# A change to a kernel

A Trainium2 kernel in raw Bass. Each change is traced through the code before it is run; then its result is given, and at the end why.

## The inputs

From the reference program:

~~~python
D_MODEL = 1024
BATCH = 1
SEQ = 512
DEPTH = 1
SB_HEADS = 8
SB_HEAD_DIM = 64
SB_BLOCK = 128
DN_HEADS = 4
DN_KEY_DIM = 128
DN_VALUE_DIM = 128
DN_CONV = 4
DN_CHUNK = 64
D_FF = 2816
N_MOD = 9
EPS = 1e-6
SB_W = SB_HEADS * SB_HEAD_DIM
DN_QK_W = DN_HEADS * DN_KEY_DIM
DN_V_W = DN_HEADS * DN_VALUE_DIM
IN_SPLITS = (SB_W, SB_W, SB_W, DN_QK_W, DN_QK_W, DN_V_W, DN_V_W, DN_HEADS, DN_HEADS, D_MODEL, D_MODEL)
IN_WIDTH = 3 * SB_W + 2 * DN_QK_W + 2 * DN_V_W + 2 * DN_HEADS + 2 * D_MODEL
kernel_name = "hybrid_stickbreak_gdn_macaron_adaln"
_drawn_inputs = setup_inputs
def setup_inputs(seed: int = 0) -> dict:
    key = jax.random.key(seed)
    ks = jax.random.split(key, 24)
    nrm = lambda k, shape, fan_in: jax.random.normal(k, shape, jnp.float32) * (fan_in ** -0.5)
    gain = lambda k, shape: 1.0 + 0.02 * jax.random.normal(k, shape, jnp.float32)
    dt = jnp.exp(jax.random.uniform(ks[14], (DEPTH, DN_HEADS), jnp.float32, np.log(1e-3), np.log(1e-1)))
    return {
        "x": jax.random.normal(ks[0], (BATCH, SEQ, D_MODEL), jnp.float32),
        "c": jax.random.normal(ks[1], (BATCH, D_MODEL), jnp.float32),
        "w_ada": nrm(ks[2], (DEPTH, D_MODEL, N_MOD * D_MODEL), D_MODEL),
        "b_ada": 0.02 * jax.random.normal(ks[3], (DEPTH, N_MOD * D_MODEL), jnp.float32),
        "g_ffn1": gain(ks[4], (DEPTH, D_MODEL)),
        "w_ffn1_in": nrm(ks[5], (DEPTH, D_MODEL, 2 * D_FF), D_MODEL),
        "w_ffn1_out": nrm(ks[6], (DEPTH, D_FF, D_MODEL), D_FF),
        "g_mix": gain(ks[7], (DEPTH, D_MODEL)),
        "w_in": nrm(ks[8], (DEPTH, D_MODEL, IN_WIDTH), D_MODEL),
        "g_q_sb": gain(ks[9], (DEPTH, SB_HEAD_DIM)),
        "g_k_sb": gain(ks[10], (DEPTH, SB_HEAD_DIM)),
        "w_conv": nrm(ks[11], (DEPTH, DN_CONV, 2 * DN_QK_W + DN_V_W), DN_CONV),
        "a_log": jnp.log(jax.random.uniform(ks[12], (DEPTH, DN_HEADS), jnp.float32, 1.0, 16.0)),
        "dt_bias": dt + jnp.log(-jnp.expm1(-dt)),
        "g_dn_out": gain(ks[13], (DEPTH, DN_VALUE_DIM)),
        "w_up_sb": nrm(ks[15], (DEPTH, SB_W, D_MODEL), SB_W),
        "w_up_dn": nrm(ks[16], (DEPTH, DN_V_W, D_MODEL), DN_V_W),
        "w_out": nrm(ks[17], (DEPTH, D_MODEL, D_MODEL), D_MODEL),
        "g_ffn2": gain(ks[18], (DEPTH, D_MODEL)),
        "w_ffn2_in": nrm(ks[19], (DEPTH, D_MODEL, 2 * D_FF), D_MODEL),
        "w_ffn2_out": nrm(ks[20], (DEPTH, D_FF, D_MODEL), D_FF),
    }
def setup_inputs(seed=0):
    import zlib
    import numpy as np
    out = dict(_drawn_inputs(seed))
    spreads = {}
    factors = {'g_ffn1': 6.603,
     'g_mix': 5.443,
     'g_q_sb': 32.003,
     'g_k_sb': 32.314,
     'g_dn_out': 24.198,
     'g_ffn2': 21.437}
    for name, (base, spread) in spreads.items():
        noise = np.random.default_rng([zlib.crc32(name.encode()), seed]).standard_normal(out[name].shape)
        drawn = base * np.exp(spread * noise) if base else spread * noise
        out[name] = __import__('jax').numpy.asarray(drawn.astype(out[name].dtype))
    for name, factor in factors.items():
        out[name] = (out[name] * factor).astype(out[name].dtype)
    return out
~~~

## The kernel

This version passes the check below. Parts that the changes do not touch are left out, as marked.

~~~python
from contextlib import ExitStack
import concourse.bass as bass
from concourse import mybir
P = 128
S = 512
D = 1024
KD = D // P
FF = 2816
KF = FF // P
HALF = KF // 2
SBH, SBD = 8, 64
DNH = 4
# ... lines 13 to 35 left out
MIXED = [("ba", 0)] + [m for h in range(4) for m in (("conv", 1 + h), ("conv", 9 + h))] \
    + [m for h in range(4) for m in (("conv", 5 + h), ("gate", h))] + [("z", h) for h in range(4)] \
    + [("gate", g) for g in range(4, 16)]
PAIR_0 = 2
# ... lines 40 to 48 stand in the diff
    return d + 3 if d <= 4 else d - 5 if d <= 8 else d - 1
def pair_unit(p, n):
    return PAIR_0 + 4 * p + n
def is_static(i):
    return isinstance(i, int)
def filler(step):
    class Fill:
        chunks, unit = 0, FILL_0
        def __call__(self, point):
            self.chunks += FILL[point]
            while self.unit < len(MIXED) and self.chunks >= KD:
                step(self.unit)
                self.unit, self.chunks = self.unit + 1, self.chunks - KD
        def rest(self):
            for m in range(self.unit, len(MIXED)):
                step(m)
    return Fill()
def laps(engine, count, lo=1, hi=1):
# ... lines 67 to 73 left out
def build(nc, x, c, w_ada, b_ada, g_ffn1, w_ffn1_in, w_ffn1_out, g_mix, w_in, g_q_sb, g_k_sb, w_conv,
# ... lines 75 to 84 left out
    with ExitStack() as ctx:
        def sb(name, shape, dt=f32, stack=ctx):
            return stack.enter_context(nc.sbuf_tensor(name, shape, dt))[tuple(slice(None) for _ in shape)]
        def sem(name):
            return ctx.enter_context(nc.semaphore(name))
# ... lines 90 to 93 left out
        ident, ones = sb("ident", [P, P]), sb("ones", [P, P])
# ... lines 95 to 113 left out
        with ExitStack() as s:
            vec_rows = sb("vec_rows", [96, P], stack=s)
            c_rows = sb("c_rows", [KD, P], stack=s)
            vec2_rows = sb("vec2_rows", [51, P], stack=s)
            x_nat = sb("x_nat", [P, NB, D], stack=s)
            ada_early = sb("ada_early", [P, EARLY, KD, PIECE], stack=s)
        with ExitStack() as s:
            g_hi, g_lo = sb("g_hi", [P, KF, S], f32r, stack=s), sb("g_lo", [P, KF, S], f32r, stack=s)
            with ExitStack() as t:
                ada_raw = sb("ada_raw", [P, 2, KD, P], stack=t)
            with ExitStack() as t:
                out_nat = sb("out_nat", [P, 2, NB, P], stack=t)
        with ExitStack() as s:
            ysb_hi, ysb_lo = sb("ysb_hi", [P, 4, S], f32r, stack=s), sb("ysb_lo", [P, 4, S], f32r, stack=s)
            with ExitStack() as t:
                small = {n: sb("dn_" + n, [P, NB, DNH], stack=t) for n in
                         ("beta", "neg_beta", "a", "abs", "exp", "log", "g", "gsum", "gexp", "glast", "kdec")}
                rate = sb("rate", [P, DNH], stack=t)
                conv = sb("conv", [P, 12, S], stack=t)
                with ExitStack() as v:
                    sb_T = sb("sb_T", [P, 8, S], stack=v)
                    v_nat = sb("v_nat", [P, NB, SBH * SBD], stack=v)
                    pad = sb("pad", [P, 2, TAPS - 1 + S], stack=v)
                    att_a, att_hi = sb("att_a", [P, 2, 1280], stack=v), sb("att_hi", [P, 2, 1280], f32r, stack=v)
                    ab_T = att_a[0:2 * DNH, 1, 0:S]
                    with ExitStack() as w:
                        v_T = sb("v_T", [P, 4, S], stack=w)
                    with ExitStack() as w:
                        att_lo = sb("att_lo", [P, 2, 1280], f32r, stack=w)
                with ExitStack() as v:
                    z_gate = sb("z_gate", [P, DNH, S], stack=v)
                    inv, inv_t, sys_t, link, prod = (sb("dn_" + n, [P, 2, DNH, P], stack=v) for n in
# ... lines 146 to 152 stand in the diff
                    with ExitStack() as w:
                        ydn_hi = sb("ydn_hi", [P, 4, S], f32r, stack=w)
                        ydn_lo = sb("ydn_lo", [P, 4, S], f32r, stack=w)
            with ExitStack() as t:
                m_hi, m_lo = sb("m_hi", [P, KD, S], f32r, stack=t), sb("m_lo", [P, KD, S], f32r, stack=t)
                sb("merge_gap", [P, 2 * KD * P], stack=t)
                gates = sb("gates", [P, 2, 2, S], stack=t)
# ... lines 160 to 162 left out
        region = [ctx.enter_context(nc.psum_tensor(f"region{r}", [P, 3 * S], f32)) for r in range(2)]
        tail = ctx.enter_context(nc.psum_tensor("tail", [P, 2 * S], f32))
        def bank(b):
            t, k = (region[b // 3], b % 3) if b < 6 else (tail, b - 6)
            return t[:, k * S:(k + 1) * S]
        def heads(ap):
# ... lines 169 to 174 stand in the diff
        ada_early_in = [sem(f"ada_early_in{q}") for q in range(EARLY)]
        ada_in = [sem(f"ada_in{k}") for k in range(2)]
        c_in, c_ps, early_step, early_ps, early_mod = (sem("c_in"), sem("c_ps"), sem("early_step"), sem("early_ps"),
                                                       sem("early_mod"))
# ... lines 179 to 210 left out
        nat_ps, nat_ready, nat_v_ready = sem("nat_ps"), sem("nat_ready"), sem("nat_v_ready")
        prep_ps, dec_raw, dec_exp, dec_masked, gexp_ready = (sem("prep_ps"), sem("dec_raw"), sem("dec_exp"),
                                                             sem("dec_masked"), sem("gexp_ready"))
        glast_ready, kdec_exp, sys_ready, att_ready = (sem("glast_ready"), sem("kdec_exp"), sem("sys_ready"),
# ... lines 215 to 220 stand in the diff
                                                                 sem("o_ready"), sem("ds_ps"), sem("state_ready"))
        on_sq, on_stat, on_root, on_rs, on_scaled, on_gated = (sem("on_sq"), sem("on_stat"), sem("on_root"),
                                                               sem("on_rs"), sem("on_scaled"), sem("on_gated"))
        ydn_hi_ready = sem("ydn_hi_ready")
# ... lines 225 to 321 left out
        def _(pool):
            steps = [0]
            def then(ins):
                steps[0] += 1
                ins.then_inc(mask_step, 1)
                pool.wait_ge(mask_step, steps[0])
            def triangle(t, base, sign, op):
                then(pool.memset(t, 1.0))
                return pool.affine_select(out=t, in_=t, compare_op=op, fill=0.0, base=base,
                                          pattern=[[sign, P]], channel_multiplier=-sign)
            triangle(ident[:, :], 0, 1, ALU.is_equal).then_inc(masks, 1)
# ... lines 333 to 336 left out
            then(pool.memset(mean_64[:, :], 1.0 / SBD))
# ... lines 338 to 350 left out
            sum_squares(0)
            sum_squares(1)
            pool.wait_ge(u_lo_ready, 2 * KD)
# ... lines 354 to 362 stand in the diff
                then(pool.affine_select(out=half, in_=half, compare_op=ALU.is_ge, fill=0.0, base=0,
# ... lines 364 to 382 stand in the diff
            def split_hi(phase, i, u):
                n = phase + 4 * i + u
                if is_static(i) and n >= UNITS:
# ... lines 386 to 390 left out
                act.activation(w_hi[:, slot % 2, 0:k, :], raw[:, slot, 0:k, :], ACT.Copy).then_inc(hi_ready, 1)
# ... lines 392 to 401 left out
            def ada_scale(piece, done, arrived):
                act.wait_ge(*arrived)
                for k in range(KD):
                    ins = act.activation(piece[:, k, :], piece[:, k, :], ACT.Copy, scale=cond[:, k:k + 1])
# ... lines 406 to 416 left out
            def ffn(f, phase):
                for i in laps(act, KF // 2):
                    for jj in range(2):
# ... lines 420 to 427 left out
                        act.activation(g_hi[:, ds(j, 1), :], work[:, 1:2, :], ACT.Copy).then_inc(g_hi_ready, 1)
# ... lines 429 to 435 left out
            for k in range(KD):
                act.wait_ge(x_ps, k + 1)
                act.activation(hT[:, k, :], bank(k % 4), ACT.Copy).then_inc(h_ready, 1)
# ... lines 439 to 442 left out
            act.activation(vec[:, :], bank(7)[:, 0:96], ACT.Copy).then_inc(vec_ready, 1)
            act.activation(vec2[:, :], bank(7)[:, 128:179], ACT.Copy).then_inc(vec_ready, 1)
# ... lines 445 to 459 left out
            def evacuate(p, unit, dst):
                act.wait_ge(unit_done, unit + 1)
                act.activation(dst, bank(6 + p % 2), ACT.Copy).then_inc(proj_ready, 1)
# ... lines 463 to 467 left out
            for n in range(12):
                split_hi(SB_IN, 0, n + 2)
                act.wait_ge(unit_done, SB_IN + n + 1)
                act.activation(sb_T[:, n, :] if n < 8 else v_T[:, n - 8, :], bank(6 + n % 2), ACT.Copy).then_inc(proj_ready, 1)
# ... lines 472 to 478 left out
            act.activation(neg_incl[:, :], incl[:, :], ACT.Copy, scale=-1.0).then_inc(tri_ready, 1)
            act.activation(hide[:, :], incl[:, :], ACT.Copy, scale=HIDDEN).then_inc(tri_ready, 1)
            act.activation(neg_ones[:, :], ones[:, :], ACT.Copy, scale=-1.0).then_inc(tri_ready, 1)
            act.activation(ident_r[:, :], ident[:, :], ACT.Copy).then_inc(tri_ready, 1)
            def mixed(m):
# ... lines 484 to 487 left out
                if kind == "ba":
                    act.activation(ab_T[:, :], b[0:2 * DNH, :], ACT.Copy).then_inc(proj_ready, 1)
                elif kind == "conv":
# ... lines 491 to 495 left out
                    act.activation(pad[:, n % 2, TAPS - 1:], b, ACT.Copy).then_inc(proj_ready, 1)
                elif kind == "z":
                    act.activation(z_gate[:, d, :], b, ACT.Copy).then_inc(proj_ready, 1)
                else:
                    if d:
                        act.wait_ge(gate_stored, 16 * d)
                    act.activation(rstd[:, :], b, ACT.Copy).then_inc(proj_ready, 1)
            mixed(0)
            for b in range(NB):
                act.wait_ge(vt_ps, b + 1)
                act.activation(v_nat[:, b, :], bank(4 + b % 2), ACT.Copy).then_inc(v_nat_ready, 1)
# ... lines 507 to 517 left out
            for p in range(SBH // 2):
                both = (2 * p, 2 * p + 1)
# ... lines 520 to 522 left out
                for h in both:
                    act.activation(att_a[:, h % 2, :], region[h % 2][:, 0:1280], ACT.Abs).then_inc(soft_step, 1)
# ... lines 525 to 531 left out
                for h in both:
                    act.wait_ge(keep_ready, h + 1)
                    act.activation(att_hi[:, h % 2, :], att_a[:, h % 2, :], ACT.Copy).then_inc(keep_hi, 1)
                mixed(pair_unit(p, 1))
                for h in both:
                    act.wait_ge(logw_ps, h + 1)
                    act.activation(att_a[:, h % 2, :], region[h % 2][:, 0:1280], ACT.Exp).then_inc(attw_ready, 1)
                mixed(pair_unit(p, 2))
                act.wait_ge(y_ps, p + 1)
                act.activation(ysb_hi[:, p, :], region[0][:, 0:S], ACT.Copy).then_inc(y_hi_ready, 1)
# ... lines 542 to 544 left out
            act.activation(small["gsum"], gsum, ACT.Copy).then_inc(gsum_act, 1)
# ... lines 546 to 557 left out
            for m in range(DNH):
                both = (2 * m, 2 * m + 1)
# ... lines 560 to 562 left out
                else:
                    fill("l2")
                for r in both:
# ... lines 566 to 568 left out
                    act.activation(flat(link, r % 2), bank(r % 4), ACT.Ln, bias=eps[:, 0:1]).then_inc(l2_root, 1)
                for r in both:
                    act.wait_ge(l2_root, 4 * m + r % 2 + 1)
                    rs = flat(link, r % 2)
                    act.activation(rs, rs, ACT.Exp, scale=-0.5).then_inc(l2_root, 1)
            fill("start")
            for q in range(NB):
                act.wait_ge(nat_ps, q + 1)
                act.activation(v_dn[:, q], heads(bank(4 + q % 2)), ACT.Copy).then_inc(nat_v_ready, 1)
            act.wait_ge(l2_ready, 8)
            for q in range(NB):
                act.wait_ge(nat_ps, NB + q + 1)
                act.activation(k_dn[:, q], heads(bank(2 * (q % 2))), ACT.Copy).then_inc(nat_ready, 1)
            act.wait_ge(proj_ready, 12 + FILL_0)
            act.activation(z_gate[:, :, :], z_gate[:, :, :], ACT.Silu).then_inc(z_silu, 1)
            for pair in range(NB // 2):
                both = (2 * pair, 2 * pair + 1)
                for b in both:
# ... lines 587 to 590 left out
                    act.wait_ge(prep_ps, b + 1)
                    act.activation(inv[:, e], heads(region[e][:, 0:S]), ACT.Exp).then_inc(gexp_ready, 1)
                    act.wait_ge(glast_ready, b + 1)
                    act.activation(small["kdec"][:, b], small["kdec"][:, b], ACT.Exp).then_inc(kdec_exp, 1)
# ... lines 595 to 608 stand in the diff
                            act.activation(flat(k_dn, b), bank(3 * b + 1), ACT.Ln, bias=eps[:, 0:1]).then_inc(on_root, 1)
                        for b in range(2):
                            act.wait_ge(on_root, b + 1)
# ... lines 612 to 618 stand in the diff
                    ins.then_inc(kexp_ready, 1)
                    act.wait_ge(kexp_ready, b + 1)
                    for h in range(DNH):
                        ins = act.activation(k_dn[:, b, h], k_dn[:, b, h], ACT.Copy,
                                             scale=small["kdec"][:, b, h:h + 1])
                    ins.then_inc(kdec_ready, 1)
                fill("solve")
                for b in both:
                    act.wait_ge(uw_ps, b + 1)
                    for h in range(DNH):
                        ins = act.activation(v_dn[:, b, h], region[b % 2][:, h * P:(h + 1) * P], ACT.Copy,
                                             scale=small["beta"][:, b, h:h + 1])
                    ins.then_inc(u_ready, 1)
                fill("solved")
                for b in both:
                    fill("step")
# ... lines 635 to 639 left out
                    act.activation(flat(v_dn, b), region[b % 2][:, 0:S], ACT.Square).then_inc(on_sq, 1)
                    act.activation(conv[:, 8:12, b * P:(b + 1) * P], heads(region[b % 2][:, 0:S]),
                                   ACT.Copy).then_inc(o_ready, 1)
            fill("last")
# ... lines 644 to 647 left out
            for h in range(DNH):
                act.activation(ydn_hi[:, h, :], conv[:, 8 + h, :], ACT.Copy).then_inc(ydn_hi_ready, 1)
# ... lines 650 to 654 left out
            for i in range(2):
                for oo in range(4):
# ... lines 657 to 661 left out
                    act.activation(m_hi[:, ds(o, 1), :], ssq[:, :].unsqueeze(1), ACT.Copy).then_inc(m_hi_ready, 1)
# ... lines 663 to 687 left out
        def _(dve):
            def split_lo(phase, i, u):
# ... lines 690 to 694 left out
                dve.tensor_tensor(w_lo[:, slot % 2, 0:k, :], raw[:, slot, 0:k, :],
                                  w_hi[:, slot % 2, 0:k, :].bitcast(f32), ALU.subtract).then_inc(lo_ready, 1)
# ... lines 697 to 712 left out
            def columns(col, b, cols, tmp, biased, step0):
                n, steps = cols // P, [step0]
                def then(ins):
                    steps[0] = steps[0] + 1
                    ins.then_inc(mod_step, 1)
                    dve.wait_ge(mod_step, steps[0])
# ... lines 719 to 727 left out
            def newton(dst, b, tmp, done, n):
                dve.scalar_tensor_tensor(tmp, bank(b), EPS, dst, ALU.add, ALU.mult).then_inc(done, 1)
                dve.wait_ge(done, 3 * n + 1)
                dve.scalar_tensor_tensor(tmp, tmp, -0.5, dst, ALU.mult, ALU.mult).then_inc(done, 1)
                dve.wait_ge(done, 3 * n + 2)
                dve.scalar_tensor_tensor(dst, tmp, 1.5, dst, ALU.add, ALU.mult).then_inc(done, 1)
# ... lines 734 to 737 left out
            def norm(s):
# ... lines 739 to 743 left out
                dve.scalar_tensor_tensor(scale_col[:, s, :], mod[:, SC[s] * KD:SC[s] * KD + KD], 1.0, gain,
                                         ALU.add, ALU.mult).then_inc(cols_ready, 1)
# ... lines 746 to 748 left out
                def low(k):
                    dve.wait_ge(u_hi_ready, KD * s + k + 1)
                    dve.scalar_tensor_tensor(u_lo[:, k, :], work[:, k % 2, :],
                                             mod[:, SH[s] * KD + k:SH[s] * KD + k + 1], u_hi[:, k, :].bitcast(f32),
                                             ALU.add, ALU.subtract).then_inc(u_lo_ready, 1)
                for k in range(KD):
# ... lines 755 to 757 left out
                    dve.scalar_tensor_tensor(work[:, k % 2, :], hT[:, k, :], scale_col[:, s, k:k + 1], rstd[:, :],
                                             ALU.mult, ALU.mult).then_inc(normed_ready, 1)
                low(KD - 2)
                low(KD - 1)
            def gate_columns(s, factor):
                dve.wait_ge(mod_ready, (GT[s] * KD + KD - LATE) // 4)
                dve.tensor_scalar(gate_col[:, s, :], mod[:, GT[s] * KD:GT[s] * KD + KD], factor, None,
                                  ALU.mult).then_inc(cols_ready, 1)
# ... lines 766 to 771 left out
            def ffn_in(f, phase):
                for i in laps(dve, KF // 2):
                    for jj in range(2):
# ... lines 775 to 784 left out
                        dve.tensor_tensor(g_lo[:, ds(j, 1), :], work[:, 1:2, :], g_hi[:, ds(j, 1), :].bitcast(f32),
                                          ALU.subtract).then_inc(g_lo_ready, 1)
# ... lines 787 to 830 left out
            dve.tensor_scalar(qk_gain[:, 0:1], vec2[:, 49:50], SBD ** -0.5, None, ALU.mult).then_inc(gain_ready, 1)
            dve.tensor_copy(qk_gain[:, 1:2], vec2[:, 50:51]).then_inc(gain_ready, 1)
            dve.wait_ge(gain_ready, 2)
            for n in range(12):
                split_lo(SB_IN, 0, n + 2)
                if 2 <= n < 10:
# ... lines 837 to 840 left out
                    dve.scalar_tensor_tensor(sb_T[:, r, :], sb_T[:, r, :], qk_gain[:, r % 2:r % 2 + 1],
                                             rs[:, :], ALU.mult, ALU.mult).then_inc(qk_ready, 1)
# ... lines 843 to 869 left out
            dve.scalar_tensor_tensor(small["abs"], small["a"], -1.0, small["a"], ALU.mult, ALU.max).then_inc(gate_dve, 1)
            dve.tensor_scalar(small["neg_beta"], small["beta"], -1.0, None, ALU.mult).then_inc(gate_dve, 1)
# ... lines 872 to 888 left out
            for p in range(SBH // 2):
# ... lines 890 to 898 left out
                dve.tensor_tensor(ysb_lo[:, p, :], region[0][:, 0:S], ysb_hi[:, p, :].bitcast(f32), ALU.subtract)\
# ... lines 900 to 903 left out
            tmp = prod[:, 0].rearrange("p h e -> p (h e)")
            for m in range(DNH):
                if m < DNH - 1:
                    mixed(Z_0 + 1 + m)
                else:
                    fill("l2")
                for r in (2 * m, 2 * m + 1):
                    rs, cc = flat(link, r % 2), L2[r]
                    dve.wait_ge(l2_root, 4 * m + r % 2 + 3)
                    newton(rs, r % 4, tmp, l2_rs, r)
                    dve.scalar_tensor_tensor(conv[:, cc, :], conv[:, cc, :], float(P) ** -0.5 if cc < 4 else 1.0,
                                             rs, ALU.mult, ALU.mult).then_inc(l2_ready, 1)
            fill("start")
            def output_norm(b):
# ... lines 918 to 921 left out
                dve.scalar_tensor_tensor(o_b, o_b, vec2[:, 48:49], k_dn[:, b], ALU.mult, ALU.mult)\
# ... lines 923 to 925 left out
                dve.tensor_tensor(o_b, o_b, z_gate[:, :, b * P:(b + 1) * P], ALU.mult).then_inc(on_gated, 1)
            for pair in range(NB // 2):
                both = (2 * pair, 2 * pair + 1)
                for b in both:
                    e = b % 2
                    gsums = heads(region[e][:, 0:S])
                    dec = heads(work[:, e, :])
                    dve.wait_ge(prep_ps, b + 1)
                    dve.wait_ge(gsum_act, 2)
                    for h in range(DNH):
                        ins = dve.tensor_scalar(dec[:, h], gsums[:, h], small["gsum"][:, b, h:h + 1], 0.0,
                                                ALU.subtract, ALU.min)
                    ins.then_inc(dec_raw, 1)
                    dve.wait_ge(gexp_ready, b + 1)
                    dve.tensor_tensor(small["kdec"][:, b], gsums[:, :, P - 1], small["gsum"][:, b], ALU.subtract)
                    dve.tensor_copy(small["glast"][:, b], inv[:, e, :, P - 1]).then_inc(glast_ready, 1)
                    queries = conv[:, 0:4, b * P:(b + 1) * P]
                    dve.tensor_tensor(queries, queries, inv[:, e], ALU.mult)
                    dve.wait_ge(dec_masked, b + 1)
                    dve.tensor_tensor(att_t[:, e], heads(region[e][:, 2 * S:3 * S]), dec, ALU.mult)\
                        .then_inc(att_ready, 1)
                    for h in range(DNH):
                        ins = dve.scalar_tensor_tensor(sys_t[:, e, h], region[e][:, S + h * P:S + (h + 1) * P],
                                                       small["beta"][:, b, h:h + 1], dec[:, h], ALU.mult, ALU.mult)
# ... lines 950 to 973 stand in the diff
                    dve.tensor_copy(w_t[:, b % 2], heads(region[b % 2][:, S:2 * S])).then_inc(w_ready, 1)
                fill("solved")
                for b in both:
                    e = b % 2
                    if b == 0:
                        dve.wait_ge(u_ready, 1)
                        dve.tensor_copy(v_new, v_dn[:, 0]).then_inc(v_new_ready, 1)
                        fill("step")
                        dve.wait_ge(ds_ps, 1)
                        dve.tensor_copy(state, heads(region[e][:, S:2 * S])).then_inc(state_ready, 1)
# ... lines 984 to 986 left out
                    for h in range(DNH):
                        ins = dve.scalar_tensor_tensor(v_new[:, h], region[e][:, 2 * S + h * P:2 * S + (h + 1) * P],
                                                       small["neg_beta"][:, b, h:h + 1], v_dn[:, b, h],
                                                       ALU.mult, ALU.add)
                    ins.then_inc(v_new_ready, 1)
                    fill("step")
                    if b == NB - 1:
                        output_norm(b - 1)
                    if b < NB - 1:
                        dve.wait_ge(ds_ps, b + 1)
                        dve.wait_ge(state_ready, b)
                        for h in range(DNH):
                            ins = dve.scalar_tensor_tensor(state[:, h], state[:, h], small["glast"][:, b, h:h + 1],
                                                           region[e][:, S + h * P:S + (h + 1) * P],
                                                           ALU.mult, ALU.add)
                        ins.then_inc(state_ready, 1)
            fill("last")
            output_norm(NB - 1)
            fill.rest()
            for h in range(DNH):
                dve.wait_ge(ydn_hi_ready, h + 1)
                dve.tensor_tensor(ydn_lo[:, h, :], conv[:, 8 + h, :], ydn_hi[:, h, :].bitcast(f32),
                                  ALU.subtract).then_inc(branch_lo, 1)
            dve.wait_ge(gate_stored, 16 * 2 * KD)
            with dve.Fori(0, 2) as i:
                for oo in range(4):
# ... lines 1013 to 1017 left out
                    dve.tensor_tensor(ssq[:, :], gates[:, e, 0, :], bank(2 * e), ALU.mult).then_inc(part_ready, 1)
                    dve.tensor_tensor(rstd[:, :], gates[:, e, 1, :], bank(2 * e + 1), ALU.mult).then_inc(part_ready, 1)
# ... lines 1020 to 1022 left out
                    dve.tensor_tensor(m_lo[:, ds(o, 1), :], ssq[:, :].unsqueeze(1), m_hi[:, ds(o, 1), :].bitcast(f32),
                                      ALU.subtract).then_inc(branch_lo, 1)
# ... lines 1025 to 1033 left out
        def _(pe):
# ... lines 1035 to 1102 left out
            pe.transpose(bank(6)[:, 0:KD], c_rows[:, :], ident[0:KD, 0:KD]).then_inc(c_ps, 1)
# ... lines 1104 to 1113 left out
            pe.transpose(bank(7)[:, 128:179], vec2_rows[:, :], ident[0:51, 0:51]).then_inc(vec_ps, 1)
# ... lines 1115 to 1190 left out
            for p in range(SBH // 2):
                both = (2 * p, 2 * p + 1)
# ... lines 1193 to 1210 left out
            def fill(point, chunks=None):
                for _ in range(FILL[point] if chunks is None else chunks):
                    m, k = FILL_0 + done[0] // KD, done[0] % KD
                    if m < len(MIXED):
                        mixed(m, k, k + 1)
                        done[0] += 1
# ... lines 1217 to 1233 left out
            for q in range(NB):
                if q >= 2:
                    pe.wait_ge(nat_v_ready, q - 1)
                for h in range(DNH):
                    ins = pe.transpose(bank(4 + q % 2)[:, h * P:(h + 1) * P], conv[:, 8 + h, q * P:(q + 1) * P],
                                       ident[:, :])
                ins.then_inc(nat_ps, 1)
            pe.wait_ge(l2_ready, 8)
            for q in range(NB):
                if q >= 2:
                    pe.wait_ge(nat_ready, q - 1)
                for h in range(DNH):
                    ins = pe.transpose(bank(2 * (q % 2))[:, h * P:(h + 1) * P], conv[:, 4 + h, q * P:(q + 1) * P],
                                       ident[:, :])
# ... lines 1248 to 1254 left out
            for pair in range(NB // 2):
                both = (2 * pair, 2 * pair + 1)
                for b in both:
                    e, cols = b % 2, slice(b * P, (b + 1) * P)
# ... lines 1259 to 1266 left out
                    for h in range(DNH):
                        pe.matmul(region[e][:, h * P:(h + 1) * P], small["g"][:, b, h:h + 1].to_broadcast([P, P]),
                                  upto[:, :], start=True, stop=True)
                    for h in range(DNH):
                        pe.matmul(region[e][:, S + h * P:S + (h + 1) * P], conv[:, 4 + h, cols], conv[:, 4 + h, cols],
                                  start=True, stop=True)
                    for h in range(DNH):
                        ins = pe.matmul(region[e][:, 2 * S + h * P:2 * S + (h + 1) * P], conv[:, 4 + h, cols],
                                        conv[:, h, cols], start=True, stop=True)
                    ins.then_inc(prep_ps, 1)
                fill("prep")
                for b in both:
# ... lines 1279 to 1321 stand in the diff
                    for h in range(DNH):
                        ins = pe.matmul(region[e][:, S + h * P:S + (h + 1) * P], prod[:, e, h], inv_t[:, e, h],
                                        start=True, stop=True)
                    ins.then_inc(uw_ps, 1)
                fill("solved")
                for b in both:
                    e, cols = b % 2, slice(b * P, (b + 1) * P)
                    pe.wait_ge(w_ready, b + 1)
                    pe.wait_ge(u_ready, b + 1)
                    if b:
                        pe.wait_ge(state_ready, b)
                        for h in range(DNH):
                            ins = pe.matmul(region[e][:, 2 * S + h * P:2 * S + (h + 1) * P], w_t[:, e, h],
# ... lines 1335 to 1337 left out
                    for h in range(DNH if b else 0):
                        pe.matmul(region[e][:, h * P:(h + 1) * P], state[:, h], conv[:, h, cols],
                                  start=h == 0, stop=False)
                    fill("step")
# ... lines 1342 to 1344 left out
                    if b < NB - 1:
                        pe.wait_ge(kdec_ready, b + 1)
                        for h in range(DNH):
                            ins = pe.matmul(region[e][:, S + h * P:S + (h + 1) * P], k_dn[:, b, h], v_new[:, h],
                                            start=True, stop=True)
                        ins.then_inc(ds_ps, 1)
                    for h in range(DNH):
                        ins = pe.matmul(region[e][:, h * P:(h + 1) * P], v_new[:, h], att_t[:, e, h],
                                        start=b == 0 and h == 0, stop=h == DNH - 1)
                    ins.then_inc(o_ps, 1)
            fill("last")
            output_statistics(NB - 1)
            fill("last", 2 * KD * KD)
# ... lines 1358 to 1404 left out
~~~

## The check

Each version is built for the chip and then run in the instruction-level simulator with its race detector on. The run must end, and the outputs must be finite and agree with the reference within bounds. A version can fail by a data race, a semaphore race, a deadlock, NaN or inf, wrong values, a read of memory that it has not written, or a refusal by the build. The simulator fills memory that was never written with NaN and refuses most reads of bytes that still belong to an earlier tile. The race detector takes semaphore waits and drains, with what follows from them, as order. Queue order serves between TensorE's matmuls and transposes, except in the row-tile case below; on another engine it does not order a compute instruction's write after an earlier compute instruction's read, whatever the distance. It also counts as data races, when nothing orders them, two engines on one PSUM bank and 32-partition quadrant, reads included; two matmuls from different row tiles of one tiling mode into one bank and quadrant; and two Pool instructions in which different Q7 cores both read or both write the same 16 partitions, the cores being counted from each operand's start partition. A wait on an engine's compute instruction covers its earlier compute instructions. Most reads of SBUF or PSUM bytes last written under another tensor's name are refused, padding included.

## Change 1, to the kernel above

~~~diff
--- before.py
+++ after.py
@@ -40,9 +40,11 @@
 HIDDEN = -1.0e30
 Z_0 = MIXED.index(("z", 0))
 FILL_0 = Z_0 + 4
+HB = P // 2
+JOIN = 5
 CONVS = [d for kind, d in MIXED if kind == "conv"]
 SHADOW = {"keep": 20, "weights": 6, "y": 6}
-FILL = {"l2": 8, "start": 8, "prep": 12, "inv0": 2, "norm": 4, "level": 2, "solve": 3, "solved": 2, "step": 1, "last": 2}
+FILL = {"l2": 8, "start": 8, "prep": 12, "inv0": 2, "norm": 4, "level": 2, "join": 1, "solve": 2, "solved": 2, "step": 1, "last": 2}
 def unit_chunks(n):
     return HALF if F1_OUT <= n < SB_IN or n >= F2_OUT else KD
 def conv_chunk(d):
@@ -146,7 +148,7 @@
                                                     ("inv", "inv_t", "sys_t", "link", "prod"))
                     att_t, w_t = sb("att_t", [P, 2, DNH, P], stack=v), sb("w_t", [P, 2, DNH, P], stack=v)
                     state = sb("state", [P, DNH, P], stack=v)
-                    level = sb("level", [P, 7, P], stack=v)
+                    level = sb("level", [P, 7, HB], stack=v)
                     with ExitStack() as w:
                         k_dn = sb("k_dn", [P, NB, DNH, P], stack=w)
                         v_dn = sb("v_dn", [P, NB, DNH, P], stack=w)
@@ -169,6 +171,14 @@
             return ap.rearrange("p (h e) -> p h e", h=DNH)
         def each(t):
             return t.unsqueeze(1).to_broadcast([P, DNH, P])
+        def blocks64(t, e):
+            return t[:, e, :, 0:HB]
+        def tiles64(ap):
+            return ap.rearrange("p (h c) -> p h c", h=DNH)
+        def every(t):
+            return t.unsqueeze(1).to_broadcast([P, DNH, HB])
+        def part(q):
+            return slice(HB * q, HB * q + HB)
         def flat(t, b):
             return t[:, b].rearrange("p h e -> p (h e)")
         small_in, rates_in, x_in = sem("small_in"), sem("rates_in"), sem("x_in")
@@ -215,6 +225,8 @@
                                                        sem("att_ready"))
         link_ready, link_0, inv_t0, inv0_ps, inv0_ready = sem("link_ready"), sem("link_0"), sem("inv_t0"), sem("inv0_ps"), sem("inv0_ready")
         prod_ps, prod_ready, corr_ps, inv_ready = sem("prod_ps"), sem("prod_ready"), sem("corr_ps"), sem("inv_ready")
+        cross_ps, cross_copied, cross_corr, cross_ready = (sem("cross_ps"), sem("cross_copied"), sem("cross_corr"),
+                                                           sem("cross_ready"))
         kexp_ready, kdec_ready, uw_ps, u_ready, w_ready = (sem("kexp_ready"), sem("kdec_ready"), sem("uw_ps"),
                                                            sem("u_ready"), sem("w_ready"))
         ws_ps, v_new_ready, o_ps, o_ready, ds_ps, state_ready = (sem("ws_ps"), sem("v_new_ready"), sem("o_ps"),
@@ -354,9 +366,11 @@
             pool.memset(pad[:, :, 0:TAPS - 1], 0.0).then_inc(pad_zero, 1)
             pool.wait_ge(y_ps, SBH // 2)
             pool.wait_ge(conv_step, 48)
-            for l in range(7):
+            for q in range(2):
+                then(pool.tensor_copy(level[part(q), 6, :], ident[part(q), part(q)]))
+            m = sys_t[:, 1, 0, :]
+            for l in range(6):
                 k = 1 << l
-                m = level[:, l, :]
                 then(pool.memset(m, 0.0))
                 half = m.rearrange("p (a b r) -> p a b r", b=2, r=k)[:, :, 1, :]
                 then(pool.memset(half, 1.0))
@@ -364,19 +378,21 @@
                                         pattern=[[-2 * k, P // (2 * k)], [0, k]], channel_multiplier=1))
                 then(pool.affine_select(out=half, in_=half, compare_op=ALU.is_ge, fill=0.0, base=k - 1,
                                         pattern=[[2 * k, P // (2 * k)], [0, k]], channel_multiplier=-1))
+                for q in range(2):
+                    then(pool.tensor_copy(level[part(q), l, :], m[part(q), part(q)]))
             for pair in range(NB // 2):
                 for b in (2 * pair, 2 * pair + 1):
                     pool.wait_ge(dec_exp, b + 1)
                     dec = heads(work[:, b % 2, :])
                     pool.tensor_tensor(dec, dec, each(upto[:, :]), ALU.mult).then_inc(dec_masked, 1)
-                for l in range(1, 7):
+                for l in range(1, JOIN + 1):
                     for b in (2 * pair, 2 * pair + 1):
                         if l == 1:
                             pool.wait_ge(inv_t0, b + 1)
                         else:
-                            pool.wait_ge(prod_ps, 12 * pair + 2 * (l - 2) + b % 2 + 1)
-                        pool.tensor_tensor(link[:, b % 2], sys_t[:, b % 2], each(level[:, l, :]), ALU.mult)\
-                            .then_inc(link_ready, 1)
+                            pool.wait_ge(prod_ps, 2 * JOIN * pair + 2 * (l - 2) + b % 2 + 1)
+                        pool.tensor_tensor(link[:, b % 2, :, 0:HB], link[:, b % 2, :, HB:P], every(level[:, l, :]),
+                                           ALU.mult).then_inc(link_ready, 1)
             sum_squares(2)
         @block.scalar
         def _(act):
@@ -595,14 +611,16 @@
                 fill("prep")
                 for b in both:
                     act.wait_ge(inv0_ps, b + 1)
-                    act.activation(inv[:, b % 2], heads(region[b % 2][:, 0:S]), ACT.Copy).then_inc(inv0_ready, 1)
+                    act.activation(blocks64(inv, b % 2), tiles64(region[b % 2][:, 0:DNH * HB]), ACT.Copy)\
+                        .then_inc(inv0_ready, 1)
                 fill("inv0")
                 if pair:
                     fill("norm")
-                for l in range(1, 7):
+                for l in range(1, JOIN + 1):
                     for b in both:
-                        act.wait_ge(prod_ps, 12 * pair + 2 * (l - 1) + b % 2 + 1)
-                        act.activation(prod[:, b % 2], heads(region[b % 2][:, 0:S]), ACT.Copy).then_inc(prod_ready, 1)
+                        act.wait_ge(prod_ps, 2 * JOIN * pair + 2 * (l - 1) + b % 2 + 1)
+                        act.activation(blocks64(prod, b % 2), tiles64(region[b % 2][:, 0:DNH * HB]), ACT.Copy)\
+                            .then_inc(prod_ready, 1)
                     if pair and l == 1:
                         for b in range(2):
                             act.wait_ge(on_stat, b + 1)
@@ -612,7 +630,12 @@
                             act.activation(flat(k_dn, b), flat(k_dn, b), ACT.Exp, scale=-0.5).then_inc(on_root, 1)
                     fill("level")
                 for b in both:
-                    act.wait_ge(corr_ps, 12 * pair + 10 + b % 2 + 1)
+                    act.wait_ge(cross_ps, b + 1)
+                    act.activation(prod[HB:P, b % 2, :, 0:HB], tiles64(region[b % 2][HB:P, 0:DNH * HB]), ACT.Copy)\
+                        .then_inc(cross_copied, 1)
+                fill("join")
+                for b in both:
+                    act.wait_ge(cross_corr, b + 1)
                     for h in range(DNH):
                         ins = act.activation(prod[:, b % 2, h], k_dn[:, b, h], ACT.Copy,
                                              scale=small["gexp"][:, b, h:h + 1])
@@ -950,24 +973,44 @@
                     ins.then_inc(sys_ready, 1)
                     dve.wait_ge(sys_ready, b + 1)
                     dve.wait_ge(dec_masked, 1)
-                    dve.tensor_tensor(link[:, e], sys_t[:, e], each(level[:, 0, :]), ALU.mult).then_inc(link_0, 1)
-                    dve.wait_ge(link_0, b + 1)
-                    dve.tensor_tensor(inv_t[:, e], each(ident[:, :]), link[:, e], ALU.subtract).then_inc(inv_t0, 1)
+                    for q in range(2):
+                        ins = dve.tensor_copy(link[part(q), e, :, HB:P], sys_t[part(q), e, :, part(q)])
+                    ins.then_inc(link_0, 1)
+                    dve.wait_ge(link_0, 2 * b + 1)
+                    dve.tensor_tensor(link[:, e, :, 0:HB], link[:, e, :, HB:P], every(level[:, 0, :]), ALU.mult)                        .then_inc(link_0, 1)
+                    dve.wait_ge(link_0, 2 * b + 2)
+                    dve.tensor_tensor(blocks64(inv_t, e), every(level[:, 6, :]), blocks64(link, e), ALU.subtract)                        .then_inc(inv_t0, 1)
                 fill("prep")
                 fill("inv0")
                 if pair:
                     fill("norm")
                     for b in range(2):
                         output_norm(b)
-                for l in range(1, 7):
+                for l in range(1, JOIN + 1):
                     for b in both:
                         e = b % 2
-                        dve.wait_ge(corr_ps, 12 * pair + 2 * (l - 1) + e + 1)
-                        if l < 6:
-                            dve.tensor_tensor(inv[:, e], inv[:, e], heads(region[e][:, S:2 * S]), ALU.subtract)
-                        dve.tensor_tensor(inv_t[:, e], inv_t[:, e], heads(region[e][:, 2 * S:3 * S]),
-                                          ALU.subtract).then_inc(inv_ready, 1)
+                        dve.wait_ge(corr_ps, 2 * JOIN * pair + 2 * (l - 1) + e + 1)
+                        rows_i = slice(0, P if l < JOIN else HB)
+                        dve.tensor_tensor(inv[rows_i, e, :, 0:HB], inv[rows_i, e, :, 0:HB],
+                                          tiles64(region[e][rows_i, S:S + DNH * HB]), ALU.subtract)
+                        corr = tiles64(region[e][:, 2 * S:2 * S + DNH * HB])
+                        if l < JOIN:
+                            ins = dve.tensor_tensor(blocks64(inv_t, e), blocks64(inv_t, e), corr, ALU.subtract)
+                        else:
+                            for q in range(2):
+                                ins = dve.tensor_tensor(inv_t[part(q), e, :, part(q)], inv_t[part(q), e, :, 0:HB],
+                                                        corr[part(q)], ALU.subtract)
+                        ins.then_inc(inv_ready, 1)
                     fill("level")
+                for b in both:
+                    dve.wait_ge(inv_ready, 2 * JOIN * pair + 2 * (JOIN - 1) + b % 2 + 1)
+                    dve.memset(inv_t[HB:P, b % 2, :, 0:HB], 0.0)
+                fill("join")
+                for b in both:
+                    e = b % 2
+                    dve.wait_ge(cross_corr, b + 1)
+                    dve.tensor_scalar(inv_t[0:HB, e, :, HB:P], tiles64(region[e][0:HB, 2 * S:2 * S + DNH * HB]),
+                                      -1.0, None, ALU.mult).then_inc(cross_ready, 1)
                 fill("solve")
                 for b in both:
                     dve.wait_ge(uw_ps, b + 1)
@@ -1279,43 +1322,63 @@
                     e = b % 2
                     pe.wait_ge(inv_t0, b + 1)
                     for h in range(DNH):
-                        ins = pe.transpose(region[e][:, h * P:(h + 1) * P], inv_t[:, e, h], ident[:, :])
+                        for q in range(2):
+                            ins = pe.matmul(region[e][part(q), h * HB:(h + 1) * HB], inv_t[part(q), e, h, 0:HB],
+                                            level[part(q), 6, :], start=True, stop=True)
                     ins.then_inc(inv0_ps, 1)
                 fill("inv0")
                 if pair:
                     fill("norm")
                     for b in range(2):
                         output_statistics(b)
-                for l in range(1, 7):
+                for l in range(1, JOIN + 1):
                     for b in both:
                         e = b % 2
-                        pe.wait_ge(link_ready, 12 * pair + 2 * (l - 1) + e + 1)
+                        pe.wait_ge(link_ready, 2 * JOIN * pair + 2 * (l - 1) + e + 1)
                         if l == 1:
                             pe.wait_ge(inv0_ready, b + 1)
                         else:
-                            pe.wait_ge(inv_ready, 12 * pair + 2 * (l - 2) + e + 1)
+                            pe.wait_ge(inv_ready, 2 * JOIN * pair + 2 * (l - 2) + e + 1)
                         for h in range(DNH):
-                            ins = pe.matmul(region[e][:, h * P:(h + 1) * P], link[:, e, h], inv[:, e, h],
-                                            start=True, stop=True)
+                            for q in range(2):
+                                ins = pe.matmul(region[e][part(q), h * HB:(h + 1) * HB], link[part(q), e, h, 0:HB],
+                                                inv[part(q), e, h, 0:HB], start=True, stop=True)
                         ins.then_inc(prod_ps, 1)
                     for b in both:
                         e = b % 2
-                        pe.wait_ge(prod_ready, 12 * pair + 2 * (l - 1) + e + 1)
+                        pe.wait_ge(prod_ready, 2 * JOIN * pair + 2 * (l - 1) + e + 1)
                         if pair and l == 1:
                             pe.wait_ge(on_rs, 3 * e + 1)
-                        if l < 6:
-                            for h in range(DNH):
-                                pe.matmul(region[e][:, S + h * P:S + (h + 1) * P], inv_t[:, e, h], prod[:, e, h],
-                                          start=True, stop=True)
                         for h in range(DNH):
-                            ins = pe.matmul(region[e][:, 2 * S + h * P:2 * S + (h + 1) * P], prod[:, e, h],
-                                            inv_t[:, e, h], start=True, stop=True)
+                            for q in range(2 if l < JOIN else 1):
+                                pe.matmul(region[e][part(q), S + h * HB:S + (h + 1) * HB], inv_t[part(q), e, h, 0:HB],
+                                          prod[part(q), e, h, 0:HB], start=True, stop=True)
+                        for h in range(DNH):
+                            for q in range(2):
+                                ins = pe.matmul(region[e][part(q), 2 * S + h * HB:2 * S + (h + 1) * HB],
+                                                prod[part(q), e, h, 0:HB], inv_t[part(q), e, h, 0:HB],
+                                                start=True, stop=True)
                         ins.then_inc(corr_ps, 1)
                     fill("level")
+                for b in both:
+                    e = b % 2
+                    pe.wait_ge(inv_ready, 2 * JOIN * pair + 2 * (JOIN - 1) + e + 1)
+                    for h in range(DNH):
+                        ins = pe.matmul(region[e][HB:P, h * HB:(h + 1) * HB], sys_t[0:HB, e, h, HB:P],
+                                        inv[0:HB, e, h, 0:HB], start=True, stop=True)
+                    ins.then_inc(cross_ps, 1)
+                fill("join")
+                for b in both:
+                    e = b % 2
+                    pe.wait_ge(cross_copied, b + 1)
+                    for h in range(DNH):
+                        ins = pe.matmul(region[e][0:HB, 2 * S + h * HB:2 * S + (h + 1) * HB], prod[HB:P, e, h, 0:HB],
+                                        inv_t[HB:P, e, h, HB:P], start=True, stop=True)
+                    ins.then_inc(cross_corr, 1)
                 fill("solve")
                 for b in both:
                     e = b % 2
-                    pe.wait_ge(inv_ready, 12 * pair + 10 + e + 1)
+                    pe.wait_ge(cross_ready, b + 1)
                     pe.wait_ge(kexp_ready, b + 1)
                     for h in range(DNH):
                         pe.matmul(region[e][:, h * P:(h + 1) * P], inv_t[:, e, h], v_dn[:, b, h], start=True, stop=True)
~~~

### Trace

1. Hunks in order.
 - Constants: `HB=64`, `JOIN=5`; `FILL` gains `join` 1, `solve` goes 3 to 2.
 - `level` narrows to [P,7,64], so `k_dn`, `v_dn`, `ydn_hi` and `ydn_lo` move down 1792 bytes.
 - Helpers `blocks64`, `tiles64`, `every`, `part`; semaphores `cross_ps`, `cross_copied`, `cross_corr`, `cross_ready`.
 - Pool: masks built in `sys_t[:,1,0,:]` and copied by half into `level`; five link levels.
 - ACT: 64-wide `inv`/`prod` copies, cross copy, `cross_corr` wait.
 - DVE: diagonal blocks of `sys_t` packed into `link[...,HB:P]`, 64-wide corrections, zeroing memset, negated cross block.
 - PE: pairs of 64x64 matmuls in banks 0, 1, 2 of each region, then two cross matmul groups.

2. Layout, relative to stack `v`. `z_gate` 0–8192, `inv` to 12288, `inv_t` to 16384, `sys_t` to 20480, `link` to 24576, `prod` to 28672, `att_t` to 32768, `w_t` to 36864, `state` to 38912. `level` now ends at 40704, `k_dn` at 48896, `v_dn` at 57088. The scratch `m` is at 18432–18944, formerly `v_nat`. Does PE still read `v_nat`? Pool first waits `y_ps` 4, the last y matmul. `v_dn` now also covers the end of `att_hi` (49184); ACT writes it after `nat_ps`, later in PE order than those reads. Closed.

3. Pool masks. Copies at `part(1)` start at partition 64, so core 0 handles partitions that core 4 handled in full-height instructions. Is anything unwaited between them? The q=0 copy goes through `then`, whose wait covers the pad memset; every following memset, select and copy also has `then`. The Trainium skill's GPSIMD Engine Reference asks for exactly such a completion wait. The last q=1 copy is waited before `dec` work starts. Slot 6 gets 64x64 identities on both halves. Levels l=0..5 have k=1..32, so no group crosses column 64 and the diagonal cuts hold the whole mask.

4. Does DVE overwrite `m` early? It writes `sys_t[:,1]` for b=1 after `dec_masked` 2, later on Pool than all mask work; b=0 touches `sys_t[:,0]`. Closed.

5. DVE start. The copies inc `link_0` once: 1 for b=0, waited as `2*b+1`; the multiply makes 2, waited as `2*b+2`. For b=3: 7 and 8. The wait on the q=1 copy covers q=0. `level` is visible through `dec_masked`. `inv_t0` counts 1..4. The half `link[...,HB:P]` is written under its own name before Pool reads it, since Pool waits `inv_t0`.

6. Link buffer reuse. Pool l=2, pair 0, e=0 waits `prod_ps` 1, the level-1 product that read `link[...,0:HB]`. Last, l=5, pair 1, e=1: 10+6+1+1=18, which is level 4's product. In pair 1 DVE rewrites the packed half after `dec_masked` 3, behind Pool's level-5 reads; PE reads precede the `corr_ps` already waited.

7. Level counts. Each level adds 2 to `prod_ps`, `prod_ready`, `corr_ps` and `inv_ready`, ten per pair. PE level 5, pair 0: `link_ready` 9/10, `inv_ready` 7/8 for level 4. At JOIN the q=1 `inv_t` result goes to columns 64:128 and q=0 stays; the single inc is on the second and covers the first. Only rows 0:64 of `inv` are updated, matching PE's `range(1)`. All match.

8. Row tiles. q=0 uses rows and partitions 0–63, q=1 uses 64–127: different quadrants of the bank, so no clash and no clearing of each other's bits. The cross product is different: rows 0–63 write partitions 64–127 of bank 0, where level 5's q=1 row tile wrote. Is queue order all there is? No: PE waits `inv_ready` 9/10; DVE had waited `corr_ps` 9/10, on an instruction after the product. Cross correction, rows 64–127 into partitions 0–63 of bank 2, follows the same DVE event. The skill's PSUM page names this row-tile collision; the semaphore chain separates the accesses.

9. PSUM readers. Bank 0 was read by ACT under `prod_ready`, waited before level-5 corrections. ACT's cross read ends with `cross_copied`; DVE's bank 2 read ends with `cross_ready`, waited before the solve matmuls. Bank 1's last read is under `inv_ready`. In pair 1 the statistics banks keep the `on_rs` wait. PSUM writes and reads are fp32.

10. Algebra. `sys_t` is upper, so its block [0:64,64:128] is C transposed. The matmul gives C·A⁻¹ at partitions 64:128; with `inv_t[HB:P,...,HB:P]` = B⁻ᵀ the second gives (B⁻¹CA⁻¹)ᵀ at partitions 0:64, and `-1.0` supplies the sign. The lower-left block is zeroed. Every quarter of `inv_t` is thus written. The removed level-6 mask was all ones on that block, so nothing unmasked enters.

11. SBUF races at the join. The memset to `inv_t[HB:P,...,0:HB]` follows the DVE's own read by an `inv_ready` wait and PE's by `corr_ps`; `cross_ready`, on a later DVE instruction, publishes it. ACT writes `prod[HB:P]` after `cross_ps`, behind PE's correction reads. The full `prod` write waits `cross_corr`. PE's late read of `sys_t` ends before pair 1 rewrites it, as DVE waited `cross_corr`. Pair 1's ACT writes to `inv` also follow it.

12. Fill. PE, ACT and DVE each have five `level` calls and one `join`, so unit boundaries fall at the same points. PE issues cross before filling, ACT copies before its fill, and PE waits for the copy only after its own fill. No cycle. The remaining chunks go to the closing `last` and `rest`. The sync engine's waits are left out; no verdict rests on them.

13. Operands. Pool touches only SBUF; DVE has no SBUF input pair starting in different quadrants; matmul starts are 0 or 64. Closed.

14. Weighing: no fault was found. The riskiest access is the cross product into bank 0, partitions 64–127, from another row tile; `pe.wait_ge(inv_ready, 2 * JOIN * pair + 2 * (JOIN - 1) + e + 1)` closes it. A pass is forecast, with residual risk in the unprinted waits.

Verdict before the run: it passes the check (chance of passing: 85 in 100).

### Result

The version passed the check. It also gave the right result on a Trainium2 chip.

## Why change 1 passed

A near version failed with a data race:

~~~text
RaceCondition: Serialization hazard (Pool instruction with Q7 core 4 reading SBUF partitions 64-79 then Pool instruction with Q7 core 0 reading SBUF partitions 64-79): the earlier instruction is Pool instruction #73 and engine Pool is only synchronized with Pool instructions through #72 when the current instruction issues; two Q7 cores both reading, or both writing, the same 16 SBUF partitions at the same time can corrupt data and hang the Pool engine (seen on trn2 hardware). Make the Pool engine wait for the earlier instruction's completion before it issues the current one.
Earlier instruction:
[cut]
~~~

From that version to this one (the hunks that bear on the fault; 2 others are left out):

~~~diff
--- before.py
+++ after.py
@@ -177,5 +177,5 @@
             return ap.rearrange("p (h c) -> p h c", h=DNH)
         def every(t):
-            return t.unsqueeze(1).to_broadcast([HB, DNH, HB])
+            return t.unsqueeze(1).to_broadcast([P, DNH, HB])
         def part(q):
             return slice(HB * q, HB * q + HB)
@@ -393,11 +392,6 @@
                         else:
                             pool.wait_ge(prod_ps, 2 * JOIN * pair + 2 * (l - 2) + b % 2 + 1)
-                        for q in range(2):
-                            ins = pool.tensor_tensor(link[part(q), b % 2, :, 0:HB], sys_t[part(q), b % 2, :, part(q)],
-                                                     every(level[part(q), l, :]), ALU.mult)
-                        ins.then_inc(link_ready, 1)
-                for b in (2 * pair, 2 * pair + 1):
-                    pool.wait_ge(inv_ready, 2 * JOIN * pair + 2 * (JOIN - 1) + b % 2 + 1)
-                    pool.memset(inv_t[HB:P, b % 2, :, 0:HB], 0.0).then_inc(inv_zero, 1)
+                        pool.tensor_tensor(link[:, b % 2, :, 0:HB], link[:, b % 2, :, HB:P], every(level[:, l, :]),
+                                           ALU.mult).then_inc(link_ready, 1)
             sum_squares(2)
         @block.scalar
@@ -981,10 +975,10 @@
                     dve.wait_ge(dec_masked, 1)
                     for q in range(2):
-                        ins = dve.tensor_tensor(link[part(q), e, :, 0:HB], sys_t[part(q), e, :, part(q)],
-                                                every(level[part(q), 0, :]), ALU.mult)
+                        ins = dve.tensor_copy(link[part(q), e, :, HB:P], sys_t[part(q), e, :, part(q)])
                     ins.then_inc(link_0, 1)
-                    dve.wait_ge(link_0, b + 1)
-                    dve.tensor_tensor(blocks64(inv_t, e), level[:, 6, :].unsqueeze(1).to_broadcast([P, DNH, HB]),
-                                      blocks64(link, e), ALU.subtract).then_inc(inv_t0, 1)
+                    dve.wait_ge(link_0, 2 * b + 1)
+                    dve.tensor_tensor(link[:, e, :, 0:HB], link[:, e, :, HB:P], every(level[:, 0, :]), ALU.mult)                        .then_inc(link_0, 1)
+                    dve.wait_ge(link_0, 2 * b + 2)
+                    dve.tensor_tensor(blocks64(inv_t, e), every(level[:, 6, :]), blocks64(link, e), ALU.subtract)                        .then_inc(inv_t0, 1)
                 fill("prep")
                 fill("inv0")
@@ -1009,4 +1003,7 @@
                         ins.then_inc(inv_ready, 1)
                     fill("level")
+                for b in both:
+                    dve.wait_ge(inv_ready, 2 * JOIN * pair + 2 * (JOIN - 1) + b % 2 + 1)
+                    dve.memset(inv_t[HB:P, b % 2, :, 0:HB], 0.0)
                 fill("join")
                 for b in both:
~~~

The easiest place to break was the Pool link multiply. The checker's rule, settled for trn2, counts Q7 cores from the operand's start partition and forbids two of them both reading, or both writing, the same 16 partitions without a wait or an explicit drain.

The near version computed `link[part(q), b % 2, :, 0:HB]` by halves, reading `sys_t[part(q), b % 2, :, part(q)]` and `every(level[part(q), l, :])`. The q=1 inputs start at partition 64, so core 0 reads 64-79, which core 4 reads in a full-height instruction. The message names exactly these cores and says Pool was synchronized only through #72.

The message is cut before the pair. Likely #73 is the `dec` multiply of b=1. The first link multiply waits only `inv_t0` 1, which reaches back through `dec_masked` 1 to the `dec` multiply of b=0.

Here DVE first packs both diagonal blocks with `dve.tensor_copy(link[part(q), e, :, HB:P], sys_t[part(q), e, :, part(q)])`. Pool then runs one full-height `pool.tensor_tensor(link[:, b % 2, :, 0:HB], link[:, b % 2, :, HB:P], every(level[:, l, :])`, with `every` widened to P. Core k keeps the same partitions as in the `dec` multiply.

The zeroing of `inv_t[HB:P, b % 2, :, 0:HB]` also left Pool for DVE. The Pool copies that still start at 64 build `level`, each closed by `then`.

The trace in hindsight. The forecast was right. Step 3 applied the deciding rule, but only to the mask copies. Step 13 passed Pool with "Pool touches only SBUF" and never compared the link multiply with the unwaited `dec` multiply of b=1, which is where the near version likely failed. The full height of that operand is the missing reason.

Recounting confirms `link_0` 7 and 8 for b=3, `prod_ps` 18, `inv_ready` 9/10 at the join, and `k_dn` at 40704 to 48896.

Step 12 left the sync engine's waits open, and step 14 kept a residual risk in unprinted waits. The passing run settles those for the checker, and the chip run gave the right result. The row-tile switch in step 8 is closed by `inv_ready`, as written.

To carry over. When Pool work is cut into partition halves, count the Q7 cores from each operand's start partition and check for a completion wait against every neighbouring Pool instruction of another height or start, including the other buffer's multiply issued just before.
